# A change to a kernel

A Trainium2 kernel in raw Bass. Each change is traced through the code before it is run; then its result is given, and at the end why.

## The inputs

From the reference program:

~~~python
D_MODEL = 1024
BATCH = 1
SEQ = 256
DEPTH = 1
DEC_BATCH = 8
DEC_SEQ = 1
PAST_LEN = 2048
PAGE_SIZE = 128
N_BRANCH = 4
BR_WIDTH = D_MODEL // 2
N_GROUPS = 4
GROUP_CH = BR_WIDTH // N_GROUPS
CHUNK = 128
CONV_B_WIDTH = 3
POOL_WINDOWS = (2, 4, 8, 16)
POOL_STATE = max(POOL_WINDOWS) - 1
CONF_WIDTH = 31
N_EXPERTS = 64
TOP_K = 8
N_EXPERT_GROUPS = 8
TOPK_GROUPS = 4
D_EXPERT = D_MODEL // 4
D_SHARED = D_EXPERT
ROUTED_SCALE = 2.5
EPS = 1e-6
A_COLS = 2 * BR_WIDTH
B_COLS = 3 * BR_WIDTH
C_COLS = BR_WIDTH
D_COLS = 2 * BR_WIDTH
G_COLS = N_BRANCH * D_MODEL
IN_COLS = A_COLS + B_COLS + C_COLS + D_COLS + G_COLS
IN_SPLITS = (A_COLS, A_COLS + B_COLS, A_COLS + B_COLS + C_COLS, A_COLS + B_COLS + C_COLS + D_COLS)
kernel_name = "hybrid_gated_conv_pool_chunkmlp_moe_decoder_step"
~~~

The reference program's inputs, by name, type and shape:

~~~text
x_prompt: float32 [1, 256, 1024]
x_sample: float32 [8, 1, 1024]
state_conv: float32 [1, 8, 2, 512]
state_pool: float32 [1, 8, 15, 512]
state_conf: float32 [1, 8, 30, 512]
c_prompt: float32 [1, 1024]
c_sample: float32 [8, 1024]
ada_w: float32 [1, 1024, 6144]
ada_b: float32 [1, 6144]
norm1_g: float32 [1, 1024]
norm2_g: float32 [1, 1024]
w_in: float32 [1, 1024, 8192]
sgu_ln_g: float32 [1, 512]
sgu_ln_b: float32 [1, 512]
sgu_w: float32 [1, 4, 128, 128]
sgu_b: float32 [1, 4, 128]
conv_w: float32 [1, 3, 512]
pool_w: float32 [1, 4, 128, 128]
pool_scale: float32 [1, 512]
conf_w: float32 [1, 31, 512]
conf_b: float32 [1, 512]
conf_ln_g: float32 [1, 512]
conf_ln_b: float32 [1, 512]
w_branch: float32 [1, 4, 512, 1024]
w_out: float32 [1, 1024, 1024]
router_w: float32 [1, 1024, 64]
router_bias: float32 [1, 64]
e_gate: float32 [1, 64, 1024, 256]
e_up: float32 [1, 64, 1024, 256]
e_down: float32 [1, 64, 256, 1024]
s_gate: float32 [1, 1024, 256]
s_up: float32 [1, 1024, 256]
s_down: float32 [1, 256, 1024]
final_g: float32 [1024]
~~~

## The kernel

This version passes the check below. Parts that the changes do not touch are left out, as marked.

~~~python
from contextlib import ExitStack
import numpy as np
import concourse.bass as bass
from concourse import mybir
F32 = mybir.dt.float32
F32R = mybir.dt.float32r
I32 = mybir.dt.int32
BF16 = mybir.dt.bfloat16
ALU = mybir.AluOpType
ACT = mybir.ActivationFunctionType
AX = mybir.AxisListType
P = 128
D = 1024
# ... lines 14 to 17 left out
NS = 8
TOK = SEQ + NS
TILES = [(0, P), (P, P), (2 * P, NS)]
NC_ROWS = NS + 1
HC, HP, HF = 2, 15, 30
NE = 64
NG = 8
TOPG = 4
FE = D // 4
EPS = 1e-6
ROUTED_SCALE = 2.5
BLK = 512
UNIT = BLK // 2
ADA_TILE = 32
ADA_COLS = BLK // 4
# ... lines 33 to 42 left out
FIRST_BRANCH = SPLIT_AT["win", 8 + 2 * BR_ORDER[0], 0]
PER_BRANCH = 6
# ... lines 45 to 48 left out
FINAL_ORDER = (2, 0, 1)
X2_AT = {t: MIX_JOBS.index((t, 1)) + 1 for t in MIX_ORDER}
LIST_BANK = 7
# ... lines 52 to 103 left out
CAP = P
ROUNDS = -(-TOK // CAP)
UNROLL = 4
NPARAM = 8
HALF = CAP // 2
QUARTER = CAP // 4
FIXED = 4
GROUPS = NE // UNROLL - 1
ROWS_OF_JOB = (CAP, QUARTER, HALF, QUARTER)
# ... lines 113 to 118 stand in the diff
def bass_decoder_step(nc, x_prompt, x_sample, state_conv, state_pool, state_conf, c_prompt, c_sample,
                      ada_w, ada_b, norm1_g, norm2_g, w_in, sgu_ln_g, sgu_ln_b, sgu_w, sgu_b,
                      conv_w, pool_w, pool_scale, conf_w, conf_b, conf_ln_g, conf_ln_b,
# ... lines 122 to 125 left out
    with ExitStack() as ctx:
        def sb(name, shape, dt=F32):
            return ctx.enter_context(nc.sbuf_tensor(name, shape, dt))
        twins = {}
        def sb_twin(name, shape):
            t = sb(name, shape)
            at = nc.sbuf_base - 4 * int(np.prod(shape[1:]))
# ... lines 133 to 138 left out
        psum = ctx.enter_context(nc.psum_tensor("psum", [P, NBANK, 512], F32))
        wexp = sb_twin("wexp", [P, UNROLL, SLOTF])
# ... lines 141 to 144 left out
        def take(n):
            at = used[0]
# ... lines 147 to 161 left out
        x_sb = sb("x_sb", [P, 3, D])
        xn = sb_twin("xn", [P, 3, D])
        hT = sb_twin("hT", [P, KT, TOK])
        mod_room = sb("mod_room", [P, 4 * D])
        mod = mod_room[0:NC_ROWS, :]
        bc = sb("bc", [P, 4, D])
# ... lines 168 to 187 left out
        ident = sb("ident", [P, P])
# ... lines 189 to 220 left out
        cnt_f = sb("cnt_f", [P, 2])
        cnt_i = sb("cnt_i", [P, 1], I32)
        tokid_i = sb("tokid_i", [P, 3], I32)
# ... lines 224 to 229 stand in the diff
        wsr = bc[:, 0, 0:BR].rearrange("p (g q) -> p g q", g=CT)
        st_rows = bc[:, 3, :].rearrange("p (a c) -> p a c", a=2)
        st_conf, st_conv, st_pool = st_rows[:, 0, :], st_rows[:, 1, :], bc[:, 1, 0:BR]
        y_rows = mT[:, :, :].rearrange("p k t -> p (k t)")[:, 0:2 * D].rearrange("p (b d) -> p b d", b=2)
        xg = [xn[:, 0, :], xn[:, 1, :], xn[:, 2, :], bc[:, 2, :]]
        used[0] = 0
        def in_mid(n):
            at = CT * TOK + used[0]
            used[0] += n
            assert at + n <= 4 * D
            return mid[:, at:at + n]
        slot_gate = in_mid(6 * NE).rearrange("p (t a e) -> p t a e", t=3, a=2)
        slot_gate_T = in_mid(3 * P).rearrange("p (t c) -> p t c", t=3)
# ... lines 243 to 248 stand in the diff
        order_large_i = posm[:, 0:2, :].rearrange("p t e -> p (t e)").bitcast(I32)
        order_half_i, order_quarter_i = posm[:, 2, :].bitcast(I32), sel[:, 2, :].bitcast(I32)
        expert_i = sel[:, 0:2, :].rearrange("p a e -> p (a e)").bitcast(I32)
# ... lines 252 to 258 left out
        v_cols = sg[:, 0:CT, :]
        squares = early[:, AT_CGP:AT_CGP + D]
        spare_hi = [early[:, AT_GLUP:AT_GLUP + KT * UNIT], early[:, AT_YBR1:AT_YBR1 + KT * UNIT]]
# ... lines 262 to 272 stand in the diff
        bank_free = [sem(f"bank_free{b}") for b in range(NBANK)]
# ... lines 274 to 280 stand in the diff
                   x_norm h_split v_ready ws_ready ld_param pooled_ready g2_rows dconv_ready sq_ready
                   y_split m_split sel_ready h_raw oh_ready list_done shared_taken act_ready
                    tact_done x_oh x_list x_xgt x_gu x_act x_tact x_actT
# ... lines 284 to 286 left out
        S = {n: sem(n) for n in names}
        fin_ld = [sem(f"fin_ld{t}") for t in range(3)]
# ... lines 289 to 293 left out
        def await_full(eng, name):
            b, before = bank_of(name)
            eng.wait_ge(bank_full[b], before + 1)
            return psum[:, b, :]
        def free(ins, name):
            return ins.then_inc(bank_free[bank_of(name)[0]], 1)
        def await_freed(eng, name):
            b, before = bank_of(name)
            eng.wait_ge(bank_free[b], before + 1)
        def rows_of(i, t, n, a, b):
            return mod[0:n, i * D + a:i * D + b] if t == 2 else bc[0:n, i, a:b]
        def need(eng, sem_, value):
            if not isinstance(value, int) or value > 0:
                eng.wait_ge(sem_, value)
        def unit_source(kind, j, h):
# ... lines 309 to 311 left out
            at = j * BLK + h * UNIT
# ... lines 313 to 328 left out
        def await_unit(eng, u):
            i = SPLIT_AT[u]
            eng.wait_ge(ring_full[i % RING], 16 * (i // RING + 1))
        w_gu = [wexp[:, s, 0:4096].rearrange("p (a k f) -> p k a f", a=2, k=KT) for s in range(UNROLL)]
        w_dn = [wexp[:, s, 4096:6144].rearrange("p (j n) -> p j n", j=2) for s in range(UNROLL)]
        def rows_used(i, j):
            return CAP if isinstance(i, int) and i == 0 else ROWS_OF_JOB[j]
        def shared_piece_at(i, j):
            m = UNROLL * (i - SHARED_FROM) + j if isinstance(i, int) else -1
            return m if 0 <= m < 6 else None
        def slots_of(i, j):
            return max(rows_used(i, j), HALF)
# ... lines 341 to 356 stand in the diff
            sp.dma_start(crow[0:NS], c_sample).then_inc(S["ld_c"], 16)
            sp.dma_start(crow[NS:NC_ROWS], c_prompt).then_inc(S["ld_c"], 16)
            def load(dst, src, name):
# ... lines 360 to 363 left out
            def load_parameters():
                await_full(sp, ("modT", 3))
# ... lines 366 to 382 left out
            for i, u in enumerate(SPLIT):
                if i < RING:
                    await_full(sp, ("ada", i // 2))
                else:
                    await_full(sp, last_job(SPLIT[i - RING], 1))
# ... lines 388 to 390 left out
                n, at = divmod(i - FIRST_BRANCH, PER_BRANCH)
                if i >= FIRST_BRANCH:
# ... lines 393 to 397 left out
                    if 0 < n < 4 and at == 2:
                        await_full(sp, ("ada", 3 + 2 * n))
                        load_ada(4 + 2 * n)
                    if n < 4 and at == 5:
                        await_full(sp, ("ada", 4 + 2 * n))
                        load_ada(5 + 2 * n)
            await_full(sp, ("ada", 11))
# ... lines 405 to 411 stand in the diff
            sp.wait_ge(S["h2_ready"], 1)
            sp.dma_start(sh_dn, s_down[0].rearrange("(p j) n -> p j n", j=2)).then_inc(S["sh_down_load"], 16)
            def rows_of_expert(view, e):
                return view[e] if isinstance(e, int) else view[bass.ds(e, 1)].rearrange("e p n -> (e p) n")
            def expert_of(i, j):
                if isinstance(i, int) and i == 0:
                    return j
                at = UNROLL * i + j
                entry = order_i[0:1, at:at + 1] if isinstance(i, int) else order_i[0:1, bass.ds(at, 1)]
                return sp.value_load(entry, min_val=0, max_val=NE - 1)
            def load_gate_up(e, s):
                sp.dma_start(wexp[:, s, 0:2048], rows_of_expert(gate_v, e)).then_inc(gu_full[s], 16)
                sp.dma_start(wexp[:, s, 2048:4096], rows_of_expert(up_v, e)).then_inc(gu_full[s], 16)
            def load_down(e, s):
                sp.dma_start(wexp[:, s, 4096:6144], rows_of_expert(down_v, e)).then_inc(down_full[s], 16)
            sp.wait_ge(S["h2_stored"], 3 * 16)
# ... lines 428 to 436 left out
            def reload(i, s):
                n = UNROLL * i + s
                e = expert_of(i, s)
                sp.wait_ge(S["up_done"], n - 3)
# ... lines 441 to 445 left out
                sp.wait_ge(S["down_done"], 2 * (n - 4))
# ... lines 447 to 454 left out
            sp.wait_ge(S["down_done"], 2 * (NE - 4))
            load_down(final, UNROLL - 1)
            def extra(r, job, n):
                sp.wait_ge(S["x_xt"], n + 1)
# ... lines 459 to 471 stand in the diff
                dst = y_sample[:, 0, :] if t == 2 else y_prompt[0, t0:t0 + n, :]
                sp.dma_start(dst, x_sb[0:n, t, :]).then_inc(S["out_done"], 16)
            sp.wait_ge(S["out_done"], 3 * 16)
        @block.gpsimd
        def _(pool):
            n_chain = [0]
            def link(ins):
                n_chain[0] += 1
                ins.then_inc(S["pool_chain"], 1)
                pool.wait_ge(S["pool_chain"], n_chain[0])
            g = nc.gpsimd
            link(g.memset(ident[:], 0.0))
            g.affine_select(out=ident[:], in_=ident[:], compare_op=ALU.not_equal, fill=1.0, base=0,
                            pattern=[[-1, P]], channel_multiplier=1).then_inc(S["consts"], 1)
# ... lines 486 to 492 left out
            g.affine_select(out=lower[:], in_=lower[:], compare_op=ALU.is_ge, fill=0.0, base=-1,
                            pattern=[[1, P]], channel_multiplier=-1)
            g.affine_select(out=trig[:], in_=trig[:], compare_op=ALU.is_ge, fill=0.0, base=-1,
                            pattern=[[1, NG], [-1, NG]], channel_multiplier=0)
            g.affine_select(out=valid[:], in_=valid[:], compare_op=ALU.is_ge, fill=0.0, base=TOK - 1,
                            pattern=[[-P, 3]], channel_multiplier=-1)
            g.iota(iota_i, pattern=[[1, 16]], base=0, channel_multiplier=0)
            g.iota(order_large_i.rearrange("p (a b m l) -> p a b m l", a=2, b=2, m=8), pattern=[[8, 2], [64, 2], [1, 8], [16, 4]],
                   base=0, channel_multiplier=0)
# ... lines 502 to 519 left out
            g.affine_select(out=wsr, in_=wsr, compare_op=ALU.is_ge, fill=0.0, base=0,
                            pattern=[[0, CT], [-1, P]], channel_multiplier=1).then_inc(S["wg_masked"], 1)
# ... lines 522 to 525 left out
            def spread(i):
# ... lines 527 to 533 left out
                g.dma_start(h_table[i:i + 1], mod[NS:NC_ROWS, i * D:(i + 1) * D]).then_inc(S["row_out"], 16)
                pool.wait_ge(S["row_out"], 16 * (i + 1))
                need(pool, S["rows_spread"], 16 * i)
                g.dma_start(bc[:, i, :], h_table[i:i + 1, :].to_broadcast([P, D])).then_inc(S["rows_spread"], 16)
            for i in range(4):
                spread(i)
            pool.wait_ge(S["rows_spread"], 4 * 16)
            for m, t in enumerate(MIX_ORDER):
                t0, n = TILES[t]
# ... lines 543 to 549 stand in the diff
                e = UNROLL * i + j
                pool.wait_ge(S["lst_ready"], e + 1)
                need(pool, S["xt_done"], e - 3)
                pool.sem_inc(S["dma_may_go"], 1)
# ... lines 554 to 557 left out
            def scatter(i, j):
                e = UNROLL * i + j
                pool.wait_ge(S["scatter_row_ready"], e + 1)
                need(pool, S["scattered"], 16 * e)
                pool.wait_ge(S["ys_act"], e + 1)
                pool.wait_ge(S["ys_dve"], e + 1)
                pool.sem_inc(S["dma_may_go"], 1)
                n = rows_used(i, j)
                g.indirect_dma_start(out=y_even, out_offset=bass.IndirectOffsetOnAxis(ap=scatter_row[0:n, j, :].bitcast(mybir.dt.uint32), axis=0),
                                     in_=y_rows[0:n, j % 2, :], in_offset=None,
                                     bounds_check=last_token, oob_is_err=False, compute_op=ALU.add).then_inc(S["scattered"], 16)
            await_full(pool, ("h2T", MIX_ORDER[-1], 1))
            for j in range(UNROLL):
# ... lines 571 to 579 stand in the diff
            body(0, first=True)
            body(1)
            for i in range(2, SHARED_FROM + 2):
                body(i)
# ... lines 584 to 592 stand in the diff
                g.indirect_dma_start(out=xg[0], out_offset=None, in_=h_table,
                                     in_offset=bass.IndirectOffsetOnAxis(ap=idx[:, 0, 0:1].bitcast(mybir.dt.uint32), axis=0),
# ... lines 595 to 607 stand in the diff
        @block.tensor
        def _(pe):
            mm = nc.tensor.matmul
# ... lines 611 to 725 left out
            for n, k in enumerate(BR_ORDER):
# ... lines 727 to 743 left out
                for d in range(KT):
# ... lines 745 to 748 left out
                    at = d % 2 * P
# ... lines 750 to 753 left out
            def turn_h(t):
                t0, n = TILES[t]
# ... lines 756 to 761 left out
            for t, j in MIX_JOBS:
                t0, n = TILES[t]
# ... lines 764 to 776 left out
            def logits(out, t, ks):
                t0, n = TILES[t]
# ... lines 779 to 837 left out
            def shared_down(m):
                t, h = divmod(m, 2)
                t0, n = TILES[t]
# ... lines 841 to 875 left out
            def turn_act(i, j):
                e = UNROLL * i + j
                pe.wait_ge(S["act_ready"], e + 1)
                need(pe, S["actT_ready"], e)
                if rows_used(i, j) == QUARTER:
                    turn(psum[:, 2, 0:P], act[:, j % 2, 0:P], P).then_inc(S["tact_done"], 1)
                    return
                for h in range(2):
                    last = turn(psum[:, 2, h * P:(h + 1) * P], act[:, j % 2, h:FE:2], P)
                last.then_inc(S["tact_done"], 1)
            def down(i, j):
                e = UNROLL * i + j
                a, w = actT[:, j % 2], w_dn[j]
                pe.wait_ge(S["actT_ready"], e + 1)
                pe.wait_ge(down_full[j], 16 * (i + 1))
                need(pe, S["ys_act"], e)
                if rows_used(i, j) == QUARTER:
                    need(pe, S["ys_dve"], e)
                    for f in range(2):
                        for q in range(4):
                            last = mm(psum[q * QUARTER:(q + 1) * QUARTER, 3 + q // 2, 0:FE], a[:, f, 0:QUARTER], w[:, f, q * FE:(q + 1) * FE],
                                      start=(f == 0), stop=(f == 1), tile_position=(0, q * QUARTER))
                            if f and q % 2:
                                last.then_inc(S["down_done"], 1)
                elif rows_used(i, j) == CAP:
                    for h in range(2):
                        if h:
                            need(pe, S["ys_dve"], e)
                        for f in range(2):
                            last = mm(psum[:, 3 + h, :], a[:, f, :], w[:, f, h * BLK:(h + 1) * BLK], start=(f == 0), stop=(f == 1))
                        last.then_inc(S["down_done"], 1)
                else:
                    need(pe, S["ys_dve"], e)
                    for f in range(2):
                        left = mm(psum[HALF:CAP, 3, :], a[:, f, 0:HALF], w[:, f, 0:BLK], start=(f == 0), stop=(f == 1), tile_position=(0, HALF))
                        if f:
                            left.then_inc(S["down_done"], 1)
                        right = mm(psum[0:HALF, 4, :], a[:, f, 0:HALF], w[:, f, BLK:], start=(f == 0), stop=(f == 1), tile_position=(0, 0))
                    right.then_inc(S["down_done"], 1)
# ... lines 915 to 919 left out
            def sort():
                pe.wait_ge(S["sort_back"], 1)
                pe.wait_ge(S["sort_rank"], 1)
# ... lines 923 to 928 stand in the diff
                    pi, pj = (i if j else i - 1), (j - 1) % UNROLL
                    up(i, j, (0, 1, 2, 3))
                    if prev:
                        if first and j == 1:
                            pe.wait_ge(S["job_ready"], 1)
                        if shared_piece_at(pi, pj) is not None:
                            pe.wait_ge(S["shared_taken"], shared_piece_at(pi, pj) + 1)
                        turn_act(pi, pj)
                    else:
                        turn_for_sort()
                    up(i, j, (4, 5, 6, 7))
                    if not (last and j == UNROLL - 1):
                        turn_rows(i if j < 3 else i + 1, (j + 1) % UNROLL)
                    if prev:
                        down(pi, pj)
                    else:
                        sort()
                    if not last:
# ... lines 947 to 952 stand in the diff
            for i in range(2, SHARED_FROM + 2):
# ... lines 954 to 962 stand in the diff
                    rhs = tab_job[:, t, :, :].rearrange("p e c -> p (e c)")[:, bass.ds(LISTC * e, LISTC)]
                    last = mm(psum[:, LIST_BANK, 0:LISTC], oh_job[:, 0, t, :], rhs, start=(t == 0), stop=(t == 2))
                last.then_inc(S["x_list"], 1)
# ... lines 966 to 968 left out
                last.then_inc(S["x_xt"], 1)
                pe.wait_ge(S["x_xgt"], n + 1)
                pe.wait_ge(S["x_w"], 48 * n + 48)
# ... lines 972 to 975 left out
                for h in range(2):
                    last = turn(psum[:, 2, h * P:(h + 1) * P], act[:, 0, h:FE:2], P)
                last.then_inc(S["x_tact"], 1)
                pe.wait_ge(S["x_actT"], n + 1)
                for h in range(2):
# ... lines 981 to 987 stand in the diff
            def link(ins):
                n_chain[0] += 1
                ins.then_inc(S["act_chain"], 1)
                ac.wait_ge(S["act_chain"], n_chain[0])
            def load(dst, src, name):
                ac.dma_start(dst, src).then_inc(S[name], 16)
            F = nc.scalar.activation
# ... lines 995 to 998 left out
            F(crow[:, :], crow[:, :], ACT.Silu).then_inc(S["c_silu"], 1)
# ... lines 1000 to 1004 left out
            def row_norm(src_sem, value, done):
# ... lines 1006 to 1009 left out
                F(st[:, :, 1], st[:, :, 0], ACT.Sqrt, scale=1.0 / D, bias=epsc[:, 0:1]).then_inc(done, 1)
# ... lines 1011 to 1013 left out
            def split_until(end):
                for m in range(n_split[0], min(end, 2 * len(SPLIT))):
# ... lines 1016 to 1020 left out
                    elif u == ("out", 0, 1):
                        await_full(ac, ("pr", 1, KT - 1))
# ... lines 1023 to 1120 left out
            def h2_out(t):
                t0, n = TILES[t]
# ... lines 1123 to 1125 left out
            for m, t in enumerate(MIX_ORDER):
                t0, n = TILES[t]
# ... lines 1128 to 1142 left out
            for j in range(2):
                b = await_full(ac, ("shared_gate", j))
                free(F(sh_silu[:, j, :], b[:, 0:TOK], ACT.Silu), ("shared_gate", j))
            def rows_out(i, j):
# ... lines 1147 to 1150 left out
                F(xgT[j % 2][:, 0:4, 0:n], psum[:, 5, :].rearrange("p (k c) -> p k c", k=4)[:, :, 0:n], ACT.Copy).then_inc(S["xgt_act"], 1)
            def act_out(i, j):
                e = UNROLL * i + j
                n = rows_used(i, j)
                ac.wait_ge(S["tact_done"], e + 1)
                need(ac, S["down_done"], 2 * e - 2)
                at = HALF if n == QUARTER else 2 * P
                F(actT[:, j % 2, :, 0:n], psum[:, 2, 0:at].rearrange("p (h c) -> p h c", h=2)[:, :, 0:n], ACT.Copy).then_inc(S["actT_ready"], 1)
            def gate_out(i, j):
# ... lines 1160 to 1162 left out
                ac.wait_ge(S["up_done"], e + 1)
                need(ac, S["act_ready"], e - 1)
                F(silu[0:n, j % 2, 0:width], psum[CAP - n:CAP, j % 2, 0:width], ACT.Silu).then_inc(S["silu_ready"], 1)
            def y_out(i, j):
                e = UNROLL * i + j
                n = rows_used(i, j)
                ac.wait_ge(S["down_done"], 2 * e + 1)
                need(ac, S["scattered"], 16 * (e - 1))
                if n == QUARTER:
                    for q in range(2):
                        last = F(y_rows[0:n, j % 2, q * FE:(q + 1) * FE], psum[q * n:(q + 1) * n, 3, 0:FE], ACT.Copy)
# ... lines 1174 to 1179 stand in the diff
                    pi, pj = (i if j else i - 1), (j - 1) % UNROLL
                    if prev:
                        act_out(pi, pj)
# ... lines 1183 to 1189 stand in the diff
            body(0, first=True)
            body(1)
            for i in range(2, SHARED_FROM + 2):
# ... lines 1193 to 1207 stand in the diff
                ac.wait_ge(S["fin_red"], m + 1)
                link(F(xn[0:n, t, :], x_sb[0:n, t, :], ACT.Square, accum_out=st[0:n, t, 0:1]))
                F(st[0:n, t, 1:2], st[0:n, t, 0:1], ACT.Sqrt, scale=1.0 / D, bias=epsc[0:n, 0:1]).then_inc(S["fin_sq"], 1)
        @block.vector
        def _(ve):
            n_chain = [0]
            V = nc.vector
            def mark(ins):
                n_chain[0] += 1
                ins.then_inc(S["dve_chain"], 1)
                return n_chain[0]
            def link(ins):
                ve.wait_ge(S["dve_chain"], mark(ins))
# ... lines 1221 to 1238 left out
            b = await_full(ve, "cT")
# ... lines 1240 to 1249 left out
            def ada_out(j):
                b = await_full(ve, ("ada", j))
                for q in range(4):
                    at = (j if j < 4 else j - 4) * BLK + q * ADA_COLS
# ... lines 1254 to 1258 left out
            def gain_out(j):
                b = await_full(ve, ("modT", j))
                gain = prm[:, :, R_N1G + j - 2:R_N1G + j - 1].to_broadcast([P, CT, NC_ROWS])
                ins = V.scalar_tensor_tensor(G1[:, CT * (j - 2):CT * (j - 1), :], b[:, 0:CT * NC_ROWS].rearrange("p (c r) -> p c r", c=CT), 1.0, gain,
# ... lines 1263 to 1441 left out
            for n, k in enumerate(BR_ORDER):
# ... lines 1443 to 1467 left out
                for d in range(KT):
# ... lines 1469 to 1479 left out
                    if n:
                        await_freed(ve, ("pr", k, d))
                        ins = V.tensor_tensor(mT[:, d - 1:d + 1, :], mT[:, d - 1:d + 1, :], sg[:, d - 1:d + 1, :], ALU.add)
# ... lines 1483 to 1494 left out
            for t, j in MIX_JOBS:
                t0, n = TILES[t]
# ... lines 1497 to 1563 left out
            def one_hot(i, j):
# ... lines 1565 to 1567 left out
                at, hot = (posm, oh) if isinstance(i, int) and i == 0 else (posm_job, oh_job)
# ... lines 1569 to 1582 left out
                    V.tensor_copy(gcol[0:n, j, :], b[:, 1:2]).then_inc(S["lst_ready"], 1)
                else:
                    V.tensor_scalar(idx[0:n, j, :], b[:, 0:1], b[:, 1:2], BIG, ALU.add, ALU.add)
                    V.tensor_scalar(gcol[0:n, j, :], b[:, 2:3], b[:, 3:4], b[:, 4:5], ALU.add, ALU.add).then_inc(S["lst_ready"], 1)
            def keep_scatter_row(i, j):
                e = UNROLL * i + j
                ve.wait_ge(S["lst_ready"], e + 1)
                need(ve, S["scattered"], 16 * (e - 3))
                n = rows_used(i, j)
                V.tensor_copy(scatter_row[0:n, j, :], idx[0:n, j, :]).then_inc(S["scatter_row_ready"], 1)
            def rows_out(i, j):
# ... lines 1594 to 1597 left out
                V.tensor_copy(xgT[j % 2][:, 4:8, 0:n], psum[:, 6, :].rearrange("p (k c) -> p k c", k=4)[:, :, 0:n]).then_inc(S["xgt_dve"], 1)
            def rows_beyond():
# ... lines 1600 to 1604 left out
                V.tensor_copy(cnt_i[:], cnt_f[:, 0:1]).then_inc(S["cnt_ready"], 1)
            def gated(i, j):
# ... lines 1607 to 1612 left out
                V.scalar_tensor_tensor(act[0:n, j % 2, 0:width], b, gcol[0:n, j, :], silu[0:n, j % 2, 0:width],
                                       ALU.mult, ALU.mult).then_inc(S["act_ready"], 1)
            def y_out(i, j):
                e = UNROLL * i + j
                ve.wait_ge(S["down_done"], 2 * e + 2)
                need(ve, S["scattered"], 16 * (e - 1))
                n = rows_used(i, j)
                if n == QUARTER:
                    for q in (2, 3):
                        last = V.tensor_copy(y_rows[0:n, j % 2, q * FE:(q + 1) * FE], psum[q * n:(q + 1) * n, 4, 0:FE])
# ... lines 1623 to 1628 stand in the diff
                    V.tensor_scalar(tab_job[:, t, :, 1], tokid[:, t:t + 1].to_broadcast([P, NE]), BIG - float(TOK_HI * (t // 2)), None, ALU.add)
                V.memset(tab_job[:, :, :, 5], 0.0)
                V.tensor_copy(slot_gate[:, :, 0, :], posm[:])
# ... lines 1632 to 1653 left out
            def body(i, first=False, last=False):
                for j in range(UNROLL):
                    prev = not (first and j == 0)
                    pi, pj = (i if j else i - 1), (j - 1) % UNROLL
                    if not prev:
# ... lines 1659 to 1669 stand in the diff
                        one_hot(i + 1, j)
                    if not last:
# ... lines 1672 to 1677 stand in the diff
                t, h = divmod(m, 2)
                n, a = TILES[t][1], slice(h * BLK, (h + 1) * BLK)
                if m == 0:
                    ve.wait_ge(S["rows_spread"], 4 * 16)
                ve.wait_ge(S["shared_done"], m + 1)
                V.tensor_tensor(sh_part[0:n], psum[0:n, 2, :], rows_of(3, t, n, a.start, a.stop), ALU.mult).then_inc(S["shared_taken"], 1)
                ve.wait_ge(S["shared_taken"], m + 1)
                link(V.tensor_tensor(x_sb[0:n, t, a], x_sb[0:n, t, a], sh_part[0:n], ALU.add))
            def shared_act(j):
                b = await_full(ve, ("shared_up", j))
                await_freed(ve, ("shared_gate", j))
                free(V.tensor_tensor(sh_actT[:, j, :], b[:, 0:TOK], sh_silu[:, j, :], ALU.mult), ("shared_up", j))
# ... lines 1690 to 1701 left out
            body(0, first=True)
            body(1)
            for i in range(2, SHARED_FROM + 2):
# ... lines 1705 to 1712 stand in the diff
                    last = V.tensor_scalar(by_job[:, :, :, j], by_job[:, :, :, j], float(CAP - rows), None, ALU.add)
                last.then_inc(S["x_shift"], 1)
                ve.wait_ge(S["x_shift"], 1)
            def extra(r, e, n):
# ... lines 1717 to 1723 left out
                ve.wait_ge(S["x_xt"], n + 1)
                V.tensor_copy(xgT[0], psum[:, 5:7, :].rearrange("p b (k c) -> p (b k) c", k=4)).then_inc(S["x_xgt"], 1)
                ve.wait_ge(S["x_silu"], n + 1)
                V.scalar_tensor_tensor(act[:, 0, :], psum[:, 0, FE:2 * FE], gcol[:, 0, :], silu[:, 0, :], ALU.mult, ALU.mult).then_inc(S["x_act"], 1)
# ... lines 1728 to 1739 stand in the diff
                ve.wait_ge(S["fin_sq"], m + 1)
                link(V.reciprocal(st[0:n, t, 2:3], st[0:n, t, 1:2]))
                V.scalar_tensor_tensor(x_sb[0:n, t, :], x_sb[0:n, t, :], st[0:n, t, 2:3], fing[0:n, :], ALU.mult, ALU.mult).then_inc(S["fin_ready"], 1)
# ... lines 1743 to 1761 left out
    args.append(nc.dram_tensor("y_even", (TOK, D), F32, kind="Internal").ap())
    args.append(nc.dram_tensor("y_odd", (TOK, D), F32, kind="Internal").ap())
# ... lines 1764 to 1766 left out
~~~

## The check

Each version is built for the chip and then run in the instruction-level simulator with its race detector on. The run must end, and the outputs must be finite and agree with the reference within bounds. A version can fail by a data race, a semaphore race, a deadlock, NaN or inf, wrong values, a read of memory that it has not written, or a refusal by the build. The simulator fills memory that was never written with NaN and refuses most reads of bytes that still belong to an earlier tile.

## Change 1, to the kernel above

~~~diff
--- before.py
+++ after.py
@@ -113,6 +113,12 @@
 LARGE = FIXED + GROUPS
 SHARED_FROM = 3
 RANK_SCALE = float(1 << 20)
+LAST = NE // UNROLL - 1
+SCATTERED = NE - UNROLL
+LAST_ROWS_AT = (0, 0, HALF, QUARTER)
+LAST_BANKS = ((5, 6), (0, 1))
+SAMPLE_BANK = LIST_BANK
+SAMPLE_TILE = 32
 SLOTF = 2 * KT * FE + 2 * D
 LISTC = 6
 TOK_HI = 256
@@ -224,6 +230,7 @@
         idx = sb("idx", [P, UNROLL, 1], I32)
         scatter_row = sb("scatter_row", [P, UNROLL, 1], I32)
         gcol = sb("gcol", [P, UNROLL, 1])
+        token_of = sb("token_of", [P, 2])
         hist = mT[:, :, :].rearrange("p k t -> p (k t)")[:, 0:4 * BR].rearrange("p (n c) -> p n c", n=4)
         hTf = hT[:, :, :].rearrange("p k t -> p (k t)")
         prow = bc[0:NPROW, 3, 0:BR]
@@ -243,6 +250,7 @@
         posm_job = in_mid(3 * NE).rearrange("p (t e) -> p t e", t=3)
         tab_job = in_mid(3 * NE * LISTC // 2).bitcast(BF16).rearrange("p (t e c) -> p t e c", t=3, c=LISTC)
         oh_job = in_mid(3 * P).bitcast(BF16).rearrange("p (b t c) -> p b t c", b=2, t=3)
+        token_order = in_mid(TOK)
         rest = slot_gate[:, :, 0, :]
         rank_of_job_i, key_bias_i = msk[:, 0, :].bitcast(I32), msk[:, 1, :].bitcast(I32)
         iota_i = bsd[:, 0, 0:16].bitcast(I32)
@@ -262,11 +270,13 @@
         silu = hTf[:, 0:512].rearrange("p (b f) -> p b f", b=2)
         act = hTf[:, 512:1024].rearrange("p (b f) -> p b f", b=2)
         actT = hTf[:, 1024:1536].rearrange("p (b j c) -> p b j c", b=2, j=2)
+        to_token = hTf[:, 1536:1536 + 2 * TOK].rearrange("p (a t) -> p a t", a=2)
         mTf = mT[:, :, :].rearrange("p k t -> p (k t)")
         sh_silu = mTf[:, 0:2 * TOK].rearrange("p (j t) -> p j t", j=2)
         sh_actT = bc[:, 0, 0:2 * TOK].rearrange("p (j t) -> p j t", j=2)
         sh_part = mod_room[:, 2 * D:2 * D + BLK]
         sh_dn = mod_room[:, 0:2 * D].rearrange("p (j n) -> p j n", j=2)
+        raw_rows = mod_room[:, 0:2 * D].rearrange("p (a d) -> p a d", a=2)
         fing = bc[:, 1, :]
         oh = bc[:, 1, 0:6 * P].rearrange("p (b t c) -> p b t c", b=2, t=3)
         bank_full = [sem(f"bank_full{b}") for b in range(NBANK)]
@@ -274,7 +284,7 @@
         ring_full = [sem(f"ring_full{s}") for s in range(RING)]
         ada_full = [sem(f"ada_full{s}") for s in range(4)]
         names = """cnt_ready ld_c ya_ready v_stored row_out rows_spread sh_load ld_mod2 consts tables_zero x2_sq
-                   sh_down_load h2_stored up_done down_done shared_done x_xt x_w moe_done
+                   sh_down_load h2_stored up_done down_done shared_done x_xt x_w tokens_in to_token_ready bank3_copied bank4_gated last_sum x_fin x_gated x_added
                    fin_ready out_done pool_chain ld_stage wg_masked states_done w_hi w_lo h2_ready
                    lst_ready xt_done dma_may_go scatter_row_ready ys_act ys_dve x2_ready
                    ld_fin x_idx x_gat x_y x_sc scattered st_stored c_silu
@@ -341,16 +351,22 @@
         gate_v = e_gate[0].rearrange("e (p k) f -> e p (k f)", k=KT)
         up_v = e_up[0].rearrange("e (p k) f -> e p (k f)", k=KT)
         down_v = e_down[0].rearrange("e (p j) n -> e p (j n)", j=2)
-        fin_y = wexp[:, 1, 0:3 * D].rearrange("p (t d) -> p t d", t=3)
-        def extra_passes(eng, step, prepare=None):
+        fin_y, fin_extra = [wexp[:, r, 0:3 * D].rearrange("p (t d) -> p t d", t=3) for r in (1, 2)]
+        def longest_list(eng):
             eng.wait_ge(S["cnt_ready"], 1)
-            longest = eng.value_load(cnt_i[0:1, 0:1], min_val=0, max_val=TOK)
+            return eng.value_load(cnt_i[0:1, 0:1], min_val=0, max_val=TOK)
+        def extra_passes(eng, longest, step, prepare=None, finish=None):
             with eng.If(longest > CAP):
                 if prepare:
                     prepare()
                 for r in range(1, ROUNDS):
                     with eng.Fori(0, NE) as e:
                         step(r, e, NE * (r - 1) + e)
+                if finish:
+                    finish()
+        def rows_of_last(j):
+            n = rows_used(LAST, j)
+            return slice(LAST_ROWS_AT[j], LAST_ROWS_AT[j] + n)
         block = ctx.enter_context(nc.Block())
         @block.sync
         def _(sp):
@@ -405,7 +421,7 @@
             for a, w in enumerate((s_gate, s_up)):
                 sp.dma_start(sh_gu[:, :, a, :], w[0].rearrange("(p k) f -> p k f", k=KT)).then_inc(S["sh_load"], 16)
             sp.wait_ge(S["consts"], 2)
-            for table in (y_even,):
+            for table in (y_even, y_odd):
                 for t0, p, a in ((0, P, 2), (SEQ, NS, 1)):
                     sp.dma_start(table[t0:t0 + p * a].rearrange("(p a) (b c) -> p (a b) c", p=p, c=P),
                                  zeros[0:p, :].unsqueeze(1).to_broadcast([p, a * KT, P])).then_inc(S["tables_zero"], 16)
@@ -459,13 +475,12 @@
                 e = sp.value_load(order_i[0:1, bass.ds(job, 1)], min_val=0, max_val=NE - 1)
                 for at, view in ((0, gate_v), (2048, up_v), (4096, down_v)):
                     sp.dma_start(wexp[:, 0, at:at + 2048], view[bass.ds(e, 1)].rearrange("e p n -> (e p) n")).then_inc(S["x_w"], 16)
+            def load_added():
+                sp.wait_ge(S["x_sc"], 16 * NE * (ROUNDS - 1))
+                for t, (t0, n) in enumerate(TILES):
+                    sp.dma_start(fin_extra[0:n, t], y_odd[t0:t0 + n]).then_inc(S["x_fin"], 16)
             sp.wait_ge(S["down_done"], 2 * NE)
-            extra_passes(sp, extra)
-            sp.wait_ge(S["moe_done"], 1)
-            sp.wait_ge(S["scattered"], 16 * NE)
-            for t in FINAL_ORDER:
-                t0, n = TILES[t]
-                sp.dma_start(fin_y[0:n, t], y_even[t0:t0 + n]).then_inc(fin_ld[t], 16)
+            extra_passes(sp, longest_list(sp), extra, finish=load_added)
             for m, t in enumerate(FINAL_ORDER):
                 t0, n = TILES[t]
                 sp.wait_ge(S["fin_ready"], m + 1)
@@ -543,7 +558,7 @@
                 pool.wait_ge(S["h2_ready"], m + 1)
                 g.dma_start(h_table[t0:t0 + n], xn[0:n, t, :]).then_inc(S["h2_stored"], 16)
             pool.wait_ge(S["h2_stored"], 3 * 16)
-            pool.wait_ge(S["tables_zero"], 2 * 16)
+            pool.wait_ge(S["tables_zero"], 4 * 16)
             last_token = pool.alloc_register("last_token")
             pool.reg_mov(last_token, TOK - 1)
             def gather(i, j):
@@ -571,9 +586,11 @@
                 gather(0, j)
             pool.wait_ge(S["x2_ready"], 6)
             g.dma_start(fing, final_g.rearrange("(a d) -> a d", a=1).to_broadcast([P, D])).then_inc(S["ld_fin"], 16)
+            await_full(pool, ("shared_up", 1))
+            g.iota(token_order.bitcast(I32), pattern=[[1, TOK]], base=0, channel_multiplier=0).then_inc(S["tokens_in"], 1)
             def body(i, first=False, last=False):
                 for j in range(UNROLL):
-                    if not (first and j == 0):
+                    if not (first and j == 0) and not (last and j):
                         scatter(i if j else i - 1, (j - 1) % UNROLL)
                     if not last:
                         gather(i + 1, j)
@@ -584,9 +601,11 @@
             with pool.Fori(SHARED_FROM + 2, NE // UNROLL - 1) as i:
                 body(i)
             body(NE // UNROLL - 1, last=True)
-            scatter(NE // UNROLL - 1, UNROLL - 1)
-            def all_scattered():
-                pool.wait_ge(S["scattered"], 16 * NE)
+            pool.wait_ge(S["scattered"], 16 * SCATTERED)
+            pool.wait_ge(S["up_done"], UNROLL * LAST + 2)
+            for t in FINAL_ORDER:
+                t0, n = TILES[t]
+                g.dma_start(fin_y[0:n, t], y_even[t0:t0 + n]).then_inc(fin_ld[t], 16)
             def extra(r, e, n):
                 pool.wait_ge(S["x_idx"], n + 1)
                 pool.sem_inc(S["dma_may_go"], 1)
@@ -595,13 +614,11 @@
                                      bounds_check=last_token, oob_is_err=False).then_inc(S["x_gat"], 16)
                 pool.wait_ge(S["x_y"], n + 1)
                 pool.sem_inc(S["dma_may_go"], 1)
-                g.indirect_dma_start(out=y_even, out_offset=bass.IndirectOffsetOnAxis(ap=idx[:, 0, 0:1].bitcast(mybir.dt.uint32), axis=0),
+                g.indirect_dma_start(out=y_odd, out_offset=bass.IndirectOffsetOnAxis(ap=idx[:, 0, 0:1].bitcast(mybir.dt.uint32), axis=0),
                                      in_=y_rows[:, 0, :], in_offset=None,
                                      bounds_check=last_token, oob_is_err=False, compute_op=ALU.add).then_inc(S["x_sc"], 16)
                 pool.wait_ge(S["x_sc"], 16 * n + 16)
-            extra_passes(pool, extra, all_scattered)
-            pool.sem_inc(S["moe_done"], 1)
-            all_scattered()
+            extra_passes(pool, longest_list(pool), extra)
             pool.wait_ge(S["states_done"], 3 * 16)
             pool.wait_ge(S["v_stored"], 16)
             pool.wait_ge(S["st_stored"], 6 * 16)
@@ -923,6 +940,41 @@
                 for t in range(3):
                     mm(psum[:, 2, t * P:(t + 1) * P], slot_gate_T[:, t, :], to_job[:].rearrange("p a e -> p (a e)"), start=True, stop=True)
                 mm(psum[:, 2, 3 * P:3 * P + NE], expert[:, :], to_job[:, 0, :], start=True, stop=True).then_inc(S["sort_out"], 1)
+            def last_sum(a, t, h, first=False):
+                t0, n = TILES[t]
+                out = psum[SAMPLE_TILE * h:SAMPLE_TILE * h + n, SAMPLE_BANK, :] if t == 2 else psum[:, LAST_BANKS[t][h], :]
+                y = raw_rows if t == 2 else y_rows
+                return mm(out, to_token[:, a, t0:t0 + n], y[:, a, h * BLK:(h + 1) * BLK], start=first, stop=(a == 1),
+                          tile_position=(0, SAMPLE_TILE * h if t == 2 else 0))
+            def rows_ready(jobs):
+                pe.wait_ge(S["ys_act"], jobs)
+                pe.wait_ge(S["ys_dve"], jobs)
+            def first_sums_of_large():
+                rows_ready(UNROLL * LAST + 1)
+                pe.wait_ge(S["to_token_ready"], 1)
+                pe.wait_ge(S["xgt_act"], NE)
+                pe.wait_ge(S["xgt_dve"], NE)
+                for h in range(2):
+                    last_sum(0, 0, h, first=True)
+                pe.wait_ge(S["lst_ready"], NE)
+                for h in range(2):
+                    last_sum(0, 2, h, first=True)
+            def last_sums():
+                pe.wait_ge(S["act_ready"], NE - 1)
+                last_sum(0, 1, 0, first=True)
+                turn_act(LAST, UNROLL - 1)
+                down(LAST, UNROLL - 1)
+                pe.wait_ge(S["act_ready"], NE)
+                last_sum(0, 1, 1, first=True)
+                pe.wait_ge(fin_ld[2], 16)
+                for h in range(2):
+                    mm(psum[SAMPLE_TILE * h:SAMPLE_TILE * h + NS, SAMPLE_BANK, :], ident[0:NS, 0:NS], fin_y[0:NS, 2, h * BLK:(h + 1) * BLK],
+                       start=False, stop=False, tile_position=(0, SAMPLE_TILE * h))
+                rows_ready(NE)
+                pe.wait_ge(S["to_token_ready"], 2)
+                for t in FINAL_ORDER:
+                    for h in range(2):
+                        last_sum(1, t, h).then_inc(S["last_sum"], 1)
             def body(i, first=False, last=False):
                 for j in range(UNROLL):
                     prev = not (first and j == 0)
@@ -947,6 +999,8 @@
                         token_list(i + 1, j)
                     if shared_piece_at(i, j) is not None:
                         shared_down(shared_piece_at(i, j))
+                    if last and j == 2:
+                        first_sums_of_large()
             turn_rows(0, 0)
             body(0, first=True)
             body(1)
@@ -954,9 +1008,9 @@
                 body(i)
             with pe.Fori(SHARED_FROM + 2, NE // UNROLL - 1) as i:
                 body(i)
-            body(NE // UNROLL - 1, last=True)
-            turn_act(NE // UNROLL - 1, UNROLL - 1)
-            down(NE // UNROLL - 1, UNROLL - 1)
+            longest = longest_list(pe)
+            body(LAST, last=True)
+            last_sums()
             def extra(r, e, n):
                 pe.wait_ge(S["x_oh"], n + 1)
                 for t in range(3):
@@ -981,7 +1035,7 @@
                     for f in range(2):
                         last = mm(psum[:, 3 + h, :], actT[:, 0, f, :], w_dn[0][:, f, h * BLK:(h + 1) * BLK], start=(f == 0), stop=(f == 1))
                 last.then_inc(S["x_dn"], 1)
-            extra_passes(pe, extra)
+            extra_passes(pe, longest, extra)
         @block.scalar
         def _(ac):
             n_chain = [0]
@@ -1174,6 +1228,23 @@
                     last.then_inc(S["ys_act"], 1)
                     return
                 F(y_rows[0:n, j % 2, 0:BLK], psum[CAP - n:CAP, 3, :], ACT.Copy).then_inc(S["ys_act"], 1)
+            def raw_out(j):
+                e = UNROLL * LAST + j
+                n, a, rows = rows_used(LAST, j), min(j, 1), rows_of_last(j)
+                ac.wait_ge(S["down_done"], 2 * e + 1)
+                if n == QUARTER:
+                    for q in range(4):
+                        if q == 2:
+                            last.then_inc(S["bank3_copied"], 1)
+                            ac.wait_ge(S["down_done"], 2 * e + 2)
+                            ac.wait_ge(S["bank4_gated"], j + 1)
+                        last = F(raw_rows[rows, a, q * FE:(q + 1) * FE], psum[q * n:(q + 1) * n, 3 + q // 2, 0:FE], ACT.Copy)
+                else:
+                    F(raw_rows[rows, a, 0:BLK], psum[CAP - n:CAP, 3, :], ACT.Copy).then_inc(S["bank3_copied"], 1)
+                    ac.wait_ge(S["down_done"], 2 * e + 2)
+                    ac.wait_ge(S["bank4_gated"], j + 1)
+                    last = F(raw_rows[rows, a, BLK:D], psum[0:n, 4, :], ACT.Copy)
+                last.then_inc(S["ys_act"], 1)
             def body(i, first=False, last=False):
                 for j in range(UNROLL):
                     prev = not (first and j == 0)
@@ -1183,7 +1254,9 @@
                     gate_out(i, j)
                     if not (last and j == UNROLL - 1):
                         rows_out(i if j < 3 else i + 1, (j + 1) % UNROLL)
-                    if prev:
+                    if last and j:
+                        raw_out(pj)
+                    elif prev:
                         y_out(pi, pj)
             await_full(ac, ("shared_up", 1))
             rows_out(0, 0)
@@ -1193,15 +1266,16 @@
                 body(i)
             with ac.Fori(SHARED_FROM + 2, NE // UNROLL - 1) as i:
                 body(i)
-            body(NE // UNROLL - 1, last=True)
-            act_out(NE // UNROLL - 1, UNROLL - 1)
-            y_out(NE // UNROLL - 1, UNROLL - 1)
+            longest = longest_list(ac)
+            body(LAST, last=True)
+            act_out(LAST, UNROLL - 1)
+            raw_out(UNROLL - 1)
             def extra(r, e, n):
                 ac.wait_ge(S["x_gu"], n + 1)
                 F(silu[:, 0, :], psum[:, 0, 0:FE], ACT.Silu).then_inc(S["x_silu"], 1)
                 ac.wait_ge(S["x_tact"], n + 1)
                 F(actT[:, 0], psum[:, 2, 0:2 * P].rearrange("p (h c) -> p h c", h=2), ACT.Copy).then_inc(S["x_actT"], 1)
-            extra_passes(ac, extra)
+            extra_passes(ac, longest, extra, finish=lambda: ac.wait_ge(S["x_added"], 1))
             F(sqrt_first[:], epsc[:], ACT.Sqrt)
             for m, t in enumerate(FINAL_ORDER):
                 n = TILES[t][1]
@@ -1623,6 +1697,41 @@
                     last.then_inc(S["ys_dve"], 1)
                     return
                 V.tensor_copy(y_rows[0:n, j % 2, BLK:2 * BLK], psum[0:n, 4, :]).then_inc(S["ys_dve"], 1)
+            def gated_out(j):
+                e = UNROLL * LAST + j
+                n, a, rows = rows_used(LAST, j), min(j, 1), rows_of_last(j)
+                ve.wait_ge(S["down_done"], 2 * e + 2)
+                ve.wait_ge(S["scattered"], 16 * min(e - 1, SCATTERED))
+                def gate(c0, c1, p0, bank):
+                    return V.tensor_tensor(y_rows[rows, a, c0:c1], psum[p0:p0 + n, bank, 0:c1 - c0], bc[p0:p0 + n, 3, c0:c1], ALU.mult)
+                if n == QUARTER:
+                    for q in (2, 3):
+                        last = gate(q * FE, (q + 1) * FE, q * n, 4)
+                else:
+                    last = gate(BLK, D, 0, 4)
+                last.then_inc(S["bank4_gated"], 1)
+                ve.wait_ge(S["bank3_copied"], j + 1)
+                if n == QUARTER:
+                    for q in (0, 1):
+                        last = gate(q * FE, (q + 1) * FE, q * n, 3)
+                else:
+                    last = gate(0, BLK, CAP - n, 3)
+                last.then_inc(S["ys_dve"], 1)
+            def rows_to_tokens():
+                ve.wait_ge(S["lst_ready"], NE)
+                V.tensor_copy(token_of[:, 0:1], idx[:, 0, :])
+                for j in range(1, UNROLL):
+                    rows = rows_of_last(j)
+                    at = rows.start % HALF
+                    last = V.tensor_copy(token_of[rows, 1:2], idx[at:at + rows_used(LAST, j), j, :])
+                link(last)
+                for a in range(2):
+                    V.tensor_scalar(to_token[:, a, :], token_order, token_of[:, a:a + 1], None, ALU.is_equal).then_inc(S["to_token_ready"], 1)
+            def add_table(t):
+                n = TILES[t][1]
+                ve.wait_ge(fin_ld[t], 16)
+                link(V.tensor_tensor(fin_y[0:n, t], fin_y[0:n, t], rows_of(3, t, n, 0, D), ALU.mult))
+                mark(V.tensor_tensor(x_sb[0:n, t, :], x_sb[0:n, t, :], fin_y[0:n, t], ALU.add))
             def sort_in():
                 for t in range(3):
                     V.memset(tab_job[:, t, :, 0], float(TOK_HI * (t // 2)) - BIG)
@@ -1659,11 +1768,16 @@
                         sort_in()
                     elif not last:
                         one_hot(i + 1, j)
-                    keep_scatter_row(i, j)
+                    if not last:
+                        keep_scatter_row(i, j)
+                    elif j == 0:
+                        rows_to_tokens()
                     gated(i, j)
                     if not (last and j == UNROLL - 1):
                         rows_out(i if j < 3 else i + 1, (j + 1) % UNROLL)
-                    if prev:
+                    if last and j:
+                        gated_out(pj)
+                    elif prev:
                         y_out(pi, pj)
                     else:
                         sort_out()
@@ -1672,6 +1786,9 @@
                         list_out(i + 1, j)
                     if shared_piece_at(i, j) is not None:
                         take_shared(shared_piece_at(i, j))
+                    if last and j == 2:
+                        add_table(0)
+                        add_table(1)
                     if first and j == UNROLL - 1:
                         rows_beyond()
             def take_shared(m):
@@ -1705,8 +1822,11 @@
                 body(i)
             with ve.Fori(SHARED_FROM + 2, NE // UNROLL - 1) as i:
                 body(i)
-            body(NE // UNROLL - 1, last=True)
-            y_out(NE // UNROLL - 1, UNROLL - 1)
+            ve.wait_ge(S["tokens_in"], 1)
+            link(V.tensor_copy(token_order, token_order.bitcast(I32)))
+            longest = longest_list(ve)
+            body(LAST, last=True)
+            gated_out(UNROLL - 1)
             def shift_smaller():
                 by_job = posm_job[:, :, UNROLL:].rearrange("p t (i j) -> p t i j", j=UNROLL)
                 for j, rows in enumerate(ROWS_OF_JOB):
@@ -1728,12 +1848,31 @@
                 ve.wait_ge(S["x_dn"], n + 1)
                 V.tensor_copy(y_rows[:, 0, :].rearrange("p (b n) -> p b n", b=2), psum[:, 3:5, :]).then_inc(S["x_y"], 1)
                 ve.wait_ge(S["x_sc"], 16 * n + 16)
-            extra_passes(ve, extra, shift_smaller)
-            for t in FINAL_ORDER:
+            def add_extra():
+                ve.wait_ge(S["x_fin"], 3 * 16)
+                for t, (t0, n) in enumerate(TILES):
+                    V.tensor_tensor(fin_extra[0:n, t], fin_extra[0:n, t], rows_of(3, t, n, 0, D), ALU.mult).then_inc(S["x_gated"], 1)
+                    ve.wait_ge(S["x_gated"], t + 1)
+                    last = V.tensor_tensor(x_sb[0:n, t, :], x_sb[0:n, t, :], fin_extra[0:n, t], ALU.add)
+                last.then_inc(S["x_added"], 1)
+                ve.wait_ge(S["x_added"], 1)
+            ve.wait_ge(S["dve_chain"], n_chain[0])
+            for m, t in enumerate(FINAL_ORDER):
                 n = TILES[t][1]
-                ve.wait_ge(fin_ld[t], 16)
-                link(V.tensor_tensor(fin_y[0:n, t], fin_y[0:n, t], rows_of(3, t, n, 0, D), ALU.mult))
-                V.tensor_tensor(x_sb[0:n, t, :], x_sb[0:n, t, :], fin_y[0:n, t], ALU.add).then_inc(S["fin_red"], 1)
+                for h in range(2):
+                    a = slice(h * BLK, (h + 1) * BLK)
+                    ve.wait_ge(S["last_sum"], 2 * m + h + 1)
+                    if t == 2:
+                        p0 = SAMPLE_TILE * h
+                        last = V.tensor_tensor(fin_y[0:n, t, a], psum[p0:p0 + n, SAMPLE_BANK, :], rows_of(3, t, n, a.start, a.stop), ALU.mult)
+                    else:
+                        last = V.tensor_tensor(x_sb[0:n, t, a], x_sb[0:n, t, a], psum[0:n, LAST_BANKS[t][h], :], ALU.add)
+                if t == 2:
+                    link(last)
+                    last = V.tensor_tensor(x_sb[0:n, t, :], x_sb[0:n, t, :], fin_y[0:n, t], ALU.add)
+                last.then_inc(S["fin_red"], 1)
+            ve.wait_ge(S["fin_red"], 3)
+            extra_passes(ve, longest, extra, shift_smaller, add_extra)
             ve.wait_ge(S["ld_fin"], 16)
             for m, t in enumerate(FINAL_ORDER):
                 n = TILES[t][1]
~~~

### Trace

1. Hunks in order.
- Constants: `LAST`=15, `SCATTERED`=60, row offsets (0,0,64,32), banks ((5,6),(0,1)), sample bank 7, sample tile 32.
- New SBUF `token_of` [P,2]; views `token_order` (264 columns of `mid`), `to_token` (hTf 1536:2064), `raw_rows` (mod_room 0:2048).
- Semaphores: `moe_done` goes; tokens_in, to_token_ready, bank3_copied, bank4_gated, last_sum, x_fin, x_gated, x_added come.
- `fin_extra` on wexp slot 2; `extra_passes` takes `longest` and `finish`; `rows_of_last`.
- SP: zeroes `y_odd` too, drops the final loads, adds `load_added`.
- Pool: waits tables_zero 64, adds an iota, omits the scatters of jobs 60..63, loads `fin_y`; extra scatters go to `y_odd`.
- PE: `last_sum`, `first_sums_of_large`, `last_sums`.
- ACT: `raw_out`. DVE: `gated_out`, `rows_to_tokens`, `add_table`, a new tail, `add_extra`.

2. Space. `token_order` begins at 1056+384+384+192+576+384 = 2976 and ends at 3240, under 4096. `to_token` ends at 2064 of 8·264 = 2112. `raw_rows` ends at 2048, before `sh_part` and before the gate rows mod 3D:4D. Only 8 bytes per partition are new.

3. Do old tenants still use those bytes? `sh_dn` is read by `shared_down`, whose six pieces fall in bodies 3 and 4; `raw_out` writes in body 15 after `down_done` 121, a later PE instruction. `hTf` below 1536 is already reused as scratch. The iota runs after `await_full(pool, ("shared_up", 1))`. Other users of this part of `mid` and of hTf above 1536 may stand in left-out lines; nothing printed collides.

4. Row packing. Job 60 fills rows 0:128 of a=0. Jobs 61, 62, 63 fill 0:32, 64:128 and 32:64 of a=1. Together they are all 128 rows, so the K=128 matmuls read no unwritten row of `y_rows` or `raw_rows`.

5. Token copy. For job 63, `at = rows.start % HALF` is 32, so `idx[32:64, 3]` is read though only 32 rows are used. Was it written? The list lines write `idx[0:n, j, :]` and `gcol[0:n, j, :]` with one n, partly out of sight. A quarter job's activation spans 64 rows: `act_out` takes `psum[:, 2, 0:64]` as (h=2, c=32). Its rows 32:64 must therefore be scaled by the same tokens' gates, and `slots_of` returns max(32, 64). This indicates a repeated list, with rows 32:64 naming the same tokens. The defining lines are left out, but the printed ones support it. Job 62 reads 0:64.

6. Numbers in `to_token`: I32 indices are copied to float, empty slots carry BIG, and `token_order` is converted in place after `tokens_in`. Equality gives exact 0/1 columns. `link(last)` puts a semaphore wait before the dependent read; VectorE's queue is strict FIFO. Could 0·NaN arise from an empty slot? Its gate is 0, so its row is 0 if the gathered row is finite, which is likely: the passing code transposes the same rows, and `rows_out` copies them out of PSUM.

7. Slots of `y_rows`. `gated_out(0)`, e=60, waits scattered 16·59, so job 58, the last user of slot 0, is done. `gated_out(1)` waits 16·60, covering job 59 in slot 1. Jobs 62 and 63 write disjoint rows. The scatter of job 59 remains in the last body at j=0, and `keep_scatter_row(14,3)` ran. Scatter e waits for 16·e before issuing, so partial counts cannot mix.

8. Banks 3 and 4, now read by both engines. ACT takes bank 3 after `down_done` 2e+1, increments bank3_copied, then waits bank4_gated j+1. DVE takes bank 4, increments bank4_gated, then waits bank3_copied j+1. Each first half needs nothing from the other, so there is no cycle, and they never share a bank. Does PE overwrite early? Job 60 waits on old-style reads; jobs 61, 62, 63 wait both `ys_act` and `ys_dve` before writing, and each now fires after both banks were read.

9. Gate operands. The quarter form reads `psum[96:128, 4]` with `bc[96:128, 3]`: one PSUM and one SBUF input. Sample rows stay raw and are gated afterwards with `mod`; prompt tiles share one gate row, so gating before summing is equivalent.

10. Banks 5 and 6: `first_sums_of_large` comes after `turn_rows(15,3)` and waits `xgt_act` and `xgt_dve` for 64. Bank 7 waits `lst_ready` 64, the last reader's increment. Bank 0 waits `act_ready` 63, so job 62's silu and product have been read; bank 1 waits 64. Nothing else writes these before the tail.

11. Accumulation. In bank 7, h=0 writes partitions 0:8 and h=1 writes 32:40. By the Trainium skill's PSUM page, start clears bits per bank and 32-partition quadrant, so h=1 does not clear h=0's. The identity product then adds the table, and `last_sum(1,2,h)` adds a=1. The other banks hold one group each.

12. Tail overlap: DVE may read bank 7 partitions 0:8 after last_sum 1 while PE writes 32:40. The same page says different quadrants of a bank may be accessed together, measured clean. The product from `psum[32:40]` with `mod[0:8]` has only one SBUF input, so the quadrant rule for two SBUF inputs does not apply. DVE then overwrites `fin_y[0:8, 2]`, whose PE reads precede both sums in program order.

13. `fin_y` in slot 1 covers wexp columns 0:3072. Pool waits scattered 960 and up_done 62, meaning job 61's gate/up reads are finished; its down weights lie at 4096 and above. `add_table` on DVE waits on Pool, which needs only jobs up to 61 and the scatter of 59: no cycle. The `x_sb` additions are closed by `ve.wait_ge(S["dve_chain"], n_chain[0])`.

14. End counts: last_sum reaches 6 and DVE waits for 1..6; fin_red reaches 3. Pool's and SP's moe_done lines vanish together. If the extra branch ran, `y_odd` is zeroed (4·16), SP waits 16·64·2 before loading, and ACT waits x_added.

15. Weighing: no fault follows from the printed lines. The riskiest new access is `idx[32:64, 3]`, closed by the 64-row gating of quarter jobs; next is the shared bank 7, closed by quadrant separation. The forecast is a pass, with residual doubt over left-out lines.

Verdict before the run: it passes the check (chance of passing: 73 in 100).

### Result

The version passed the check.

## Why change 1 passed

A near version deadlocked:

~~~text
DeadlockException: Deadlock detected!
simulate(): machine quiescent with 10 timeline(s) still parked — deadlock:
  Core 0: DVE waits for an instruction of its own.
  The program has branches, so an instruction said to be still to come may never run.
  Core 0: DVE is stuck at I-9086 (TensorScalarPtr, kernel.py:1880): dve_chain (Sem217) is 266 and must be >= 269. DVE I-9088 (Reciprocal, kernel.py:1879) would add 1, but comes 1 instruction after this wait, on the same engine; 1 more instruction would add to it.
[cut]
~~~

From that version to this one:

~~~diff
--- before.py
+++ after.py
@@ -285,5 +285,5 @@
         ada_full = [sem(f"ada_full{s}") for s in range(4)]
         names = """cnt_ready ld_c ya_ready v_stored row_out rows_spread sh_load ld_mod2 consts tables_zero x2_sq
-                   sh_down_load h2_stored up_done down_done shared_done x_xt x_w tokens_in to_token_ready bank3_copied bank4_gated last_sum x_fin x_added
+                   sh_down_load h2_stored up_done down_done shared_done x_xt x_w tokens_in to_token_ready bank3_copied bank4_gated last_sum x_fin x_gated x_added
                    fin_ready out_done pool_chain ld_stage wg_masked states_done w_hi w_lo h2_ready
                    lst_ready xt_done dma_may_go scatter_row_ready ys_act ys_dve x2_ready
@@ -1852,5 +1852,6 @@
                 ve.wait_ge(S["x_fin"], 3 * 16)
                 for t, (t0, n) in enumerate(TILES):
-                    link(V.tensor_tensor(fin_extra[0:n, t], fin_extra[0:n, t], rows_of(3, t, n, 0, D), ALU.mult))
+                    V.tensor_tensor(fin_extra[0:n, t], fin_extra[0:n, t], rows_of(3, t, n, 0, D), ALU.mult).then_inc(S["x_gated"], 1)
+                    ve.wait_ge(S["x_gated"], t + 1)
                     last = V.tensor_tensor(x_sb[0:n, t, :], x_sb[0:n, t, :], fin_extra[0:n, t], ALU.add)
                 last.then_inc(S["x_added"], 1)
~~~

The easiest place to break is `add_extra`, which runs only under `with eng.If(longest > CAP)`. `link` raises the Python counter `n_chain[0]` while the program is built, whether or not the branch later runs, but its `dve_chain` increment happens only if it does.

The near version put `link(...)` there once per tile, three times. Its message shows `dve_chain` at 266 with 269 required, a gap of exactly 3. The blocked instruction is a TensorScalarPtr at line 1880, and line 1879 holds the Reciprocal. Counted from the hunk headers, with one line fewer in the near version, these are the final `V.scalar_tensor_tensor` and the `link(V.reciprocal(...))` before it; the Reciprocal that the message names as still to come is the next tile's. The chain therefore stood at 265 on a skipped branch, the first reciprocal made it 266, and the wait had been built as 265+3+1.

The passing version uses `.then_inc(S["x_gated"], 1)` and `ve.wait_ge(S["x_gated"], t + 1)`. Both lie inside the branch and nothing outside reads `x_gated`, so skipping them leaves `dve_chain` equal to `n_chain[0]`. The multiply is still ordered before the add. ACT's `x_added` wait is likewise inside the branch, through `finish`.

The rule comes from the code's `mark` and `link`, and the message confirms it. The branch being taken is not shown by either run.

On a chip. No chip run of this version is shown, and a pass in the simulator leaves that open.

The trace in hindsight. The forecast was right, but no step tested the deciding risk. Step 14 considers only "if the extra branch ran"; the skipped branch, where a build-time count and a run-time semaphore can part, was not examined.

The recounts agree: 2976 to 3240 in `mid`, 16·59 and 16·60 for the scatters, `down_done` 121, 16·64·2 for `x_sc`.

Steps 3 and 5 rested on left-out lines, and step 6's finite empty rows on an inference. The pass settles for the simulator that `idx[32:64, 3]` is written and that the collisions doubted in step 3 do not occur on the path run. The branch path of step 14 is not shown to have run.

To carry over. When a change adds work inside a run-time branch, trace the skipped path too: a helper that counts increments in Python while building must not be used there if later waits outside the branch use its count and the skipped path does not make the same increments.
